# A change to a kernel

A Trainium2 kernel in raw Bass. Each change is traced through the code before it is run; then its result is given, and at the end why.

## The inputs

From the reference program:

~~~python
D_MODEL = 1024
BATCH = 1
SEQ = 512
DEPTH = 1
D_RWKV = D_MODEL
RWKV_HEAD = 64
RWKV_HEADS = D_RWKV // RWKV_HEAD
LORA_W = 64
LORA_A = 64
LORA_G = 128
DECAY_SCALE = math.exp(-0.5)
GN_EPS = 64e-5
D_CONV = D_MODEL
CONV_WIDTH = 31
N_EXPERTS = 64
TOP_K = 8
N_GROUPS = 8
TOPK_GROUPS = 4
D_EXPERT = 256
D_SHARED = 256
ROUTED_SCALE = 2.5
MOE_BLOCK = 1024
N_BRANCH = 2
LN_EPS = 1e-5
RW_SPLITS = (D_RWKV, D_RWKV, D_RWKV, LORA_W, LORA_W, LORA_A, LORA_A, LORA_G)
RW_COLS = sum(RW_SPLITS)
P_TOTAL = RW_COLS + 2 * D_CONV + N_BRANCH * D_MODEL
kernel_name = "hybrid_rwkv7_conformer_moe_encoder"
_drawn_inputs = setup_inputs
def setup_inputs(seed: int = 0) -> dict:
    key = jax.random.key(seed)
    ks = iter(jax.random.split(key, 48))
    L, D, E, F, Fs = DEPTH, D_MODEL, N_EXPERTS, D_EXPERT, D_SHARED
    beta = (8.0 * DEPTH) ** -0.25
    nrm = lambda shape, s: jax.random.normal(next(ks), shape, jnp.float32) * s
    uni = lambda shape, lo, hi: jax.random.uniform(next(ks), shape, jnp.float32, lo, hi)
    gain = lambda shape: 1.0 + nrm(shape, 0.05)
    return {
        "x": nrm((BATCH, SEQ, D), 1.0),
        "c": nrm((BATCH, D), 1.0),
        "ada_w": nrm((L, D, 6 * D), 0.5 * D ** -0.5),
        "ada_b": nrm((L, 6 * D), 0.02),
        "w_in": nrm((L, D, P_TOTAL), D ** -0.5),
        "shift_mu": uni((L, 2, RW_COLS), 0.0, 0.5),
        "w0": uni((L, 2, D_RWKV), -5.0, 1.0),
        "w_up": nrm((L, 2, LORA_W, D_RWKV), 0.1),
        "a0": nrm((L, 2, D_RWKV), 0.2),
        "a_up": nrm((L, 2, LORA_A, D_RWKV), 0.5 * LORA_A ** -0.5),
        "g_up": nrm((L, LORA_G, D_RWKV), LORA_G ** -0.5),
        "k_k": 0.85 + nrm((L, D_RWKV), 0.05),
        "k_a": gain((L, D_RWKV)),
        "r_k": nrm((L, RWKV_HEADS, RWKV_HEAD), 0.1),
        "lnx_w": gain((L, D_RWKV)),
        "lnx_b": nrm((L, D_RWKV), 0.02),
        "conv_w": nrm((L, CONV_WIDTH, D_CONV), CONV_WIDTH ** -0.5),
        "conv_b": nrm((L, D_CONV), 0.02),
        "cnorm_w": gain((L, D_CONV)),
        "cnorm_b": nrm((L, D_CONV), 0.02),
        "cpw_w": nrm((L, D_CONV, D), beta * D_CONV ** -0.5),
        "cpw_b": nrm((L, D), 0.02),
        "gate_b": nrm((L, N_BRANCH, D), 0.1),
        "w_o": nrm((L, D, D), beta * D ** -0.5),
        "ln1_w": gain((L, D)),
        "ln1_b": nrm((L, D), 0.02),
        "router_w": nrm((L, D, E), D ** -0.5),
        "router_b": nrm((L, E), 0.01),
        "exp_gate": nrm((L, E, D, F), D ** -0.5),
        "exp_up": nrm((L, E, D, F), D ** -0.5),
        "exp_down": nrm((L, E, F, D), beta * F ** -0.5),
        "sh_gate": nrm((L, D, Fs), D ** -0.5),
        "sh_up": nrm((L, D, Fs), D ** -0.5),
        "sh_down": nrm((L, Fs, D), beta * Fs ** -0.5),
        "ln2_w": gain((L, D)),
        "ln2_b": nrm((L, D), 0.02),
    }
def setup_inputs(seed=0):
    import zlib
    import numpy as np
    out = dict(_drawn_inputs(seed))
    spreads = {}
    factors = {'lnx_b': 2.804, 'conv_b': 2.867, 'cnorm_b': 3.016, 'ln2_b': 2.943, 'cnorm_w': 2.823}
    for name, (base, spread) in spreads.items():
        noise = np.random.default_rng([zlib.crc32(name.encode()), seed]).standard_normal(out[name].shape)
        drawn = base * np.exp(spread * noise) if base else spread * noise
        out[name] = __import__('jax').numpy.asarray(drawn.astype(out[name].dtype))
    for name, factor in factors.items():
        out[name] = (out[name] * factor).astype(out[name].dtype)
    return out
~~~

## The kernel

This version passes the check below. Parts that the changes do not touch are left out, as marked.

~~~python
from contextlib import ExitStack
import math
import concourse.bass as bass
from concourse import mybir
F32 = mybir.dt.float32
I32 = mybir.dt.int32
F32R = mybir.dt.float32r
ALU = mybir.AluOpType
ACT = mybir.ActivationFunctionType
AX_X = mybir.AxisListType.X
P = 128
T = 512
D = 1024
KC = D // P
TT = T // P
CW = 31
PAD = CW // 2
LN_EPS = 1e-5
RW_COLS = 3 * D + 4 * 64 + 128
# ... lines 20 to 22 left out
def hold(pool, sem, value, held):
    pool.wait_ge(sem, value)
    pool.sem_inc(held, 1)
class Chain:
    def __init__(self, eng, sem, held=None):
        self.eng, self.sem, self.n, self.trip, self.held = eng, sem, 0, 0, held
# ... lines 29 to 33 left out
    def mark(self, ins):
        ins.then_inc(self.sem, 1)
        self.n += 1
    def wait(self, but=0):
        if self.held is None:
            self.eng.wait_ge(self.sem, self.trip + self.n - but)
        else:
            hold(self.eng, self.sem, self.trip + self.n, self.held)
# ... lines 42 to 44 left out
class Scope:
# ... lines 46 to 51 left out
    def sb(self, name, shape, dt=F32):
        return self.ctx.enter_context(self.nc.sbuf_tensor(f"{self.stage}_{name}", list(shape), dt))
    def ps(self, name, shape=(P, 512)):
        return self.ctx.enter_context(self.nc.psum_tensor(f"{self.stage}_{name}", list(shape), F32))
    def sem(self, name):
        self.sems.append(self.nc.alloc_semaphore(f"{self.stage}_{name}"))
        return self.sems[-1]
# ... lines 59 to 63 left out
def scan_masks(nc, g, ch, mlow, mup, mg):
    sum64, mean64, cmask = (g[n] for n in ("sum64", "mean64", "cmask"))
    def keep(ap, base, pattern, mult, op=ALU.is_ge):
# ... lines 67 to 95 left out
    for name, wide in (("mlow", mlow), ("mup", mup)):
        narrow = g[name]
        ch(nc.gpsimd.tensor_tensor(narrow[:], wide[:, 0:below, 0:half], wide[:, 0:below, half:C], ALU.add))
        for at in (C, C + half):
            ch(nc.gpsimd.tensor_tensor(narrow[:], narrow[:], wide[:, 0:below, at:at + half], ALU.add))
# ... lines 101 to 105 left out
def columns(vec, n=KC):
    return vec.rearrange("(k p) -> p k", p=P)
N_COLS, N_PAR = 6, 7
def modulation_and_norm(nc, g, x, c, ada_w, ada_b, shift_mu, conv_w, conv_b, cnorm_w, cnorm_b, cpw_b, gate_b,
                        w0, a0, k_k, k_a, r_k, lnx_w, lnx_b, w_in):
    with ExitStack() as ctx:
        s = Scope(nc, ctx, "mod")
        GROUP = 512
        NG = 2 * D // GROUP
# ... lines 115 to 117 left out
        prow, rrow, cwr = s.sb("prow", [P, P]), s.sb("rrow", [P, P]), g["inb0"][0:CW].rearrange("p a t -> p (a t)")[:, 0:D]
        xs = g["wo0"][:].rearrange("p k n -> p (k n)").rearrange("p (t d) -> p t d", t=TT)
        xn = xs
        ccol = s.sb("ccol", [P, KC])
        bcol = s.sb("bcol", [P, 2, KC])
        mod = s.sb("mod", [P, 2, KC])
# ... lines 124 to 134 left out
        part_done = s.sem("part_done")
        tp = [s.ps(f"tp{i}") for i in range(4)]
        x_in, c_in, w_high = s.sem("x_in"), s.sem("c_in"), s.sem("w_high")
        w_pre = [s.sem(f"w_pre{n}") for n in range(RAW)]
        mod_cols, tp_high, col_done = s.sem("mod_cols"), s.sem("tp_high"), s.sem("col_done")
        aw_in = [s.sem(f"aw_in{i}") for i in range(NG)]
        silu_done, mod_done, var_done, std_done, xn_done, tp_done, tp_used, dve, masks = (s.sem(n) for n in (
            "silu_done mod_done var_done std_done xn_done tp_done tp_used dve masks".split()))
        rows_in, rows_turned, rows_read = s.sem("rows_in"), s.sem("rows_turned"), s.sem("rows_read")
# ... lines 144 to 147 left out
        def _(sp):
            sp.dma_start(ccol[:], columns(c[0])).then_inc(c_in, 16)
            sp.dma_start(xs[:], x[0].rearrange("(n p) d -> p n d", p=P)).then_inc(x_in, 16)
# ... lines 151 to 159 left out
        def _(act):
            def load_rows(to, at, vec):
                n = vec.shape[0]
                act.dma_start(to[at:at + n], vec).then_inc(rows_in, 16)
# ... lines 164 to 168 left out
            for n, vec in enumerate((conv_b, cnorm_w, cnorm_b, cpw_b)):
# ... lines 170 to 172 left out
            load_rows(prow, BIAS_ROW, split(ada_b[0, 0:2 * D]))
# ... lines 174 to 183 left out
            nc.scalar.activation(std[:], mv[:, :, 1], ACT.Sqrt, bias=g["eps"][:, 0:1]).then_inc(std_done, 1)
# ... lines 185 to 197 left out
        def _(pe):
            def turn(k):
                for t in range(TT):
                    ins = nc.tensor.transpose(tp[k % 4][:, t * P:(t + 1) * P], xn[:, t, k * P:(k + 1) * P], g["ident"][:])
                ins.then_inc(tp_done, 1)
# ... lines 203 to 230 left out
            for k in range(4):
                turn(k)
# ... lines 233 to 236 left out
            for k in range(4, KC):
                pe.wait_ge(tp_used, k - 3)
                turn(k)
        @block.vector
        def _(v):
# ... lines 242 to 263 left out
            for t in range(TT):
                for h in range(2):
                    ch.mark(nc.vector.bn_stats(stats[:, t, h, :], xs[:, t, h * 512:(h + 1) * 512]))
# ... lines 267 to 271 left out
            for t in range(TT):
                nc.vector.tensor_scalar(xn[:, t, :], xs[:, t, :], mv[:, t, 0:1], rstd[:, t:t + 1],
# ... lines 274 to 280 left out
            def u_of(h):
                cs = slice(4 * h, 4 * h + 4)
                v.wait_ge(col_done, 2 * (h + 1))
                nc.vector.scalar_tensor_tensor(mod[:, 1, cs], mc[h][:, 4:8], 1.0, bcol[:, 1, cs], ALU.add, ALU.add).then_inc(mod_cols, 1)
                nc.vector.tensor_tensor(mod[:, 0, cs], mc[h][:, 0:4], bcol[:, 0, cs], ALU.add).then_inc(mod_cols, 1)
                v.wait_ge(mod_cols, 2 * (h + 1))
                for k in range(4 * h, 4 * h + 4):
                    v.wait_ge(tp_done, k + 1)
                    nc.vector.tensor_scalar(u1[:, k], tp[k % 4][:], mod[:, 1, k:k + 1], mod[:, 0, k:k + 1],
# ... lines 290 to 312 left out
RAW, SPLIT, BANKS_P, N_ST = 5, 4, 5, 4
MOD_AFTER = list(range(20, 44, 3))
def weight_tile(w_in, cpw_w, n):
# ... lines 316 to 318 left out
    at = TILE0[kind] + i
    return w_in[0].rearrange("(k p) n -> p k n", p=P)[:, :, at * P:(at + 1) * P]
# ... lines 321 to 334 left out
def projections_and_conv(nc, g, ada_w, ada_b, w_in, cpw_w, w_up, a_up):
    with ExitStack() as ctx:
# ... lines 337 to 350 left out
        MG = 4 * D // KC
# ... lines 352 to 362 left out
        bank = [s.ps(f"bank{i}") for i in range(BANKS_P)]
        pstat, pmod, prow = s.ps("pstat"), s.ps("pmod"), s.ps("prow")
        w_at = [s.sem(f"w_at{i}") for i in range(RAW)]
        aw_at = [s.sem(f"aw_at{i}") for i in range(2)]
        stored = [s.sem(f"stored{i}") for i in range(N_ST)]
        taken = [s.sem(f"taken{i}") for i in range(BANKS_P)]
# ... lines 369 to 371 left out
        S = {n: s.sem(n) for n in names}
        keeps = [n for n, (kind, _) in enumerate(TILES) if kind not in ("ha", "hb", "gb")]
        slot_of = {n: (q % N_ST, q // N_ST) for q, n in enumerate(keeps)}
# ... lines 375 to 383 left out
        def _(sp):
# ... lines 385 to 388 left out
            def load_mod(c):
                if c >= 2:
                    sp.wait_ge(S["mod_done"], c - 1)
                sp.dma_start(aw[:, c % 2], ada_w[0, :, 2 * D + c * MG:2 * D + (c + 1) * MG].rearrange("(k p) n -> p k n", p=P)) \
# ... lines 393 to 399 left out
            def load_scan():
# ... lines 401 to 411 left out
                for d in range(2):
                    for w, up in enumerate((w_up, a_up)):
                        sp.dma_start(wst0[HEADS[d if w == 0 else 1 - d], w], up[0, d, :, 0:P]).then_inc(S["wst_in"], 16)
            sp.dma_start(brow[:], ada_b[0, 2 * D:].rearrange("(r p) -> r p", p=MG)).then_inc(S["brow_in"], 16)
            for n in range(RAW, N + RAW + 3):
# ... lines 417 to 429 left out
                if m == N_U:
                    sp.wait_ge(S["mrow_done"], 1)
                    sp.dma_start(g["mod"][0, 2 * D:].rearrange("(r p) -> r p", p=MG), mrow[:]).then_inc(S["mod_out"], 16)
# ... lines 433 to 467 left out
        def _(pe):
            def product(n):
# ... lines 470 to 474 left out
                for k in range(KC):
# ... lines 476 to 479 left out
                    for m, (a, x) in enumerate(((w_hi, u_hi), (w_lo, u_hi), (w_hi, u_lo))):
                        ins = nc.tensor.matmul(bank[b][:], a[:, slot, k], x[:, k], start=(k == 0 and m == 0),
# ... lines 482 to 511 left out
            def low_rank(d):
# ... lines 513 to 519 left out
                for h in range(2):
                    ts = slice(h * T // 2, (h + 1) * T // 2)
                    for w, o in enumerate((pmod, prow)):
# ... lines 523 to 544 left out
        def _(act):
# ... lines 546 to 550 left out
            def evict(n):
                kind, i = TILES[n]
                src, out = bank[n % BANKS_P][:], taken[n % BANKS_P]
                act.wait_ge(S["tile_done"], n + 1)
                if kind == "hb":
                    if i >= 2:
                        wait_taken(act, n - 3)
                    nc.scalar.activation(sg[:, i % 2], src, ACT.Sigmoid).then_inc(out, 1)
                elif kind == "ga":
                    nc.scalar.activation(wait_stored(act, n), src, ACT.Sigmoid, bias=cols[:, 4, i:i + 1]).then_inc(out, 1)
                elif kind == "gb":
                    nc.scalar.activation(gb[:, i], src, ACT.Sigmoid, bias=cols[:, 5, i:i + 1]).then_inc(out, 1)
                elif kind in RKV or kind == "lora":
                    tile = TILE0[kind] + i
                    nc.scalar.activation(wait_stored(act, n), src, ACT.Copy, scale=mu[:, 2, tile:tile + 1]).then_inc(S["base_done"], 1)
# ... lines 566 to 574 left out
            def root():
                act.wait_ge(S["var_done"], 1)
                nc.scalar.activation(rs[:], pstat[:], ACT.Sqrt, bias=g["eps"][:, 0:1]).then_inc(S["std_done"], 1)
            def silu(ks):
                for k in ks:
                    act.wait_ge(S["nrm"], k + 1)
                    nc.scalar.activation(hc[:, k], hc[:, k], ACT.Silu, scale=cols[:, 1, k:k + 1], bias=cols[:, 2, k:k + 1]) \
# ... lines 582 to 588 left out
            def squares_kk():
                act.wait_ge(S["inb_in"], 48)
                act.wait_ge(S["mod_done"], KC)
                nc.scalar.activation(kk0, inb0[:, 1], ACT.Copy, scale=par[:, 0, 4:5]).then_inc(S["kk_done"], 1)
                nc.scalar.activation(sq2, inb0[:, 1], ACT.Square, scale=par[:, 0, 4:5]).then_inc(S["kk_sq"], 1)
# ... lines 594 to 597 left out
            def tanh_parts(d):
                act.wait_ge(S["zw"], 2 * d + 2)
                nc.scalar.activation(tw[d], pmod[:], ACT.Tanh, scale=0.5, bias=par[:, 0, d:d + 1]).then_inc(S["th"], 1)
                nc.scalar.activation(ta[d], prow[:], ACT.Tanh, scale=0.5, bias=par[:, 0, 2 + d:3 + d]).then_inc(S["th"], 1)
            def exps(d):
# ... lines 603 to 608 left out
                nc.scalar.activation(Ls[d], Ls[d], ACT.Exp, scale=-1.0).then_inc(S["exps"], 1)
            for n in range(N):
# ... lines 611 to 620 left out
                if n == 4 * KC:
                    act.wait_ge(S["lora_in"], 64)
                    nc.scalar.activation(lo[:, 2], lo[:, 2], ACT.Sigmoid).then_inc(S["lo_tanh"], 1)
                if n == E_CONV + 2:
                    squares_kk()
                if n == E_CONV + 4:
                    root()
# ... lines 628 to 643 left out
        def _(v):
            ch = Chain(v, S["taps"])
            progress = [0]
            def low(n):
                if n >= SPLIT:
                    v.wait_ge(S["w_high"], n - SPLIT + 1)
                nc.vector.tensor_tensor(w_lo[:, n % SPLIT], w[:, n % RAW], w_hi[:, n % SPLIT].bitcast(F32), ALU.subtract) \
                  .then_inc(S["w_low"], 1)
            def evict(n):
                kind, i = TILES[n]
                src, out = bank[n % BANKS_P], taken[n % BANKS_P]
# ... lines 655 to 669 left out
            def taps(count):
                for _ in range(count):
                    q, at = divmod(progress[0], 2 * CW)
                    j, k = at // 2, 2 * q + at % 2
                    progress[0] += 1
                    if at == 0:
# ... lines 676 to 680 left out
                    else:
                        ch.wait(0 if at == 2 * CW - 1 else 1)
# ... lines 683 to 709 left out
            for n in range(2, SPLIT):
                low(n)
            for n in range(N + 1):
# ... lines 713 to 716 left out
                if SPLIT <= n + 3 < N:
                    low(n + 3)
# ... lines 719 to 742 left out
def constants(nc, g):
    with ExitStack() as ctx:
        s = Scope(nc, ctx, "const")
        ms, done = s.sem("ms"), s.sem("done")
        block = ctx.enter_context(nc.Block())
        @block.gpsimd
        def _(pool):
# ... lines 750 to 754 left out
            nc.gpsimd.memset(g["mean1024"][:], 1.0 / D).then_inc(done, 1)
# ... lines 756 to 761 left out
PAIRS = D // P
# ... lines 763 to 804 left out
def rwkv(nc, g, w_up, a_up, g_up, w_o):
    plan = BankPlan()
    with ExitStack() as ctx:
# ... lines 808 to 821 left out
        GC = g["GC"]
# ... lines 823 to 841 left out
        full = [s.sem(f"full{i}") for i in range(N_BANKS)]
        free = [s.sem(f"free{i}") for i in range(N_BANKS)]
        names = """gst_ready kk_sq kk_done th logw rated scanned edone exps kk_rn normed kb_ready qr_ready masks e0_done start_ready
            ra_ready sx_ready t_full tn_ready tt_ready s_full s_ready ys_done y_full y_read rkk bon_done gm_done cent squared scaled
            merged wo_in vchain pchain""".split()
        S = {n: s.sem(n) for n in names}
        in_ready, wst_ready = ([s.sem(f"{n}{i}") for i in range(2)] for n in ("in_ready", "wst_ready"))
        fin_ready = [s.sem(f"fin_ready{i}") for i in range(3)]
# ... lines 850 to 861 left out
        def after(eng, sem, count):
            if count > 0:
                eng.wait_ge(sem, count)
# ... lines 865 to 878 left out
        def _(sp):
            sp.sem_inc(in_ready[0], 48)
            sp.sem_inc(wst_ready[0], 64)
            def load_inputs(p):
# ... lines 883 to 889 left out
                for d in range(2):
                    for w, up in enumerate((w_up, a_up)):
# ... lines 892 to 925 left out
        def _(pool):
# ... lines 927 to 1011 left out
            def level_masks():
                for d, (low, high) in enumerate(((mlow, mup), (mup, mlow))):
                    last = mj[d][:, STEPS]
                    ch.mark(nc.gpsimd.memset(last, 0.0))
                    for b in range(2):
                        at = side[:, b:b + 1]
                        ch.mark(nc.gpsimd.tensor_scalar(mj[d][:, 0, b], high[:, 0], at, -1.0, ALU.mult, ALU.mult))
                        for twice in range(2):
                            ch.mark(nc.gpsimd.tensor_scalar(mz[d][:, twice, b], high[:, 0], at, -1.0, ALU.mult, ALU.mult))
                        ch.mark(nc.gpsimd.tensor_scalar(mj[d][:, 1:STEPS, b], low[:, 1:STEPS], at, -1.0, ALU.mult, ALU.mult))
# ... lines 1022 to 1053 left out
        def _(pe):
# ... lines 1055 to 1115 left out
            def turn(name, J):
                if not job(J):
                    return
                p, d = divmod(J, 2)
                if name == "TV":
                    pe.wait_ge(in_ready[p % 2], 48 * (p // 2 + 1))
                else:
                    pe.wait_ge(S["qr_ready" if name == "TQ" else "kb_ready"], J + 1)
                o = begin(name, J)
                for i in range(QUAD):
                    ns = slice(2 * i, 2 * i + 2)
                    src = {"TV": inb[p % 2][:, 2, i * P:(i + 1) * P], "TQ": flat(QRI[d][:, 0, ns]), "TK": flat(KB[d][:, 0, ns]),
                           "TB": flat(KB[d][:, 1, ns])}[name]
                    ins = nc.tensor.transpose(o[:, i * P:(i + 1) * P], src, g["ident"][:])
                end(ins, name, J)
# ... lines 1131 to 1140 left out
            def load_start(J):
# ... lines 1142 to 1146 left out
                for c in range(2):
                    for q, src in enumerate((T0s[J % 2], Tts[J % 2])):
# ... lines 1149 to 1195 left out
            def value_sums(J, at):
# ... lines 1197 to 1199 left out
                if at == 0:
# ... lines 1201 to 1208 left out
                of_y, of_s = at, 1 - at
                for i in range(QUAD):
                    for h in range(2):
                        n, c = QUAD * h + i, 2 * i + of_y
                        cs, ks = slice(c * C, (c + 1) * C), HEADS[of_y]
                        ins = add(ybank[HEADS[h], cs], Vtm[ks, n], MKs[d][ks, n, 1], d == 0 and at == 0 and i == 0)
                    for h in range(2):
# ... lines 1216 to 1219 left out
                        ins = add(sbank[HEADS[h], cs], Kt[ks, n], Vtm[ks, n],
                                  at == 0 and i == (0 if order(d)[NCH - 1] != of_s else 1))
                ins.then_inc(S["ys_done"], 1)
            def applied_sums(J, at):
# ... lines 1224 to 1229 left out
                pe.wait_ge(S["ys_done"], 4 * J + 2 + at)
                of_y, of_s = at, 1 - at
# ... lines 1232 to 1242 left out
                ins.then_inc(S["ys_done" if at == 0 else "s_full"], 1)
# ... lines 1244 to 1268 left out
            for p in range(-2, PAIRS + 1):
# ... lines 1270 to 1277 left out
                turn("TQ", J)
                value_sums(J - 1, 1)
                off_product(J, 2)
                turn("TV", J)
# ... lines 1282 to 1302 left out
                turn("TB", J)
                turn("TK", J)
# ... lines 1305 to 1318 left out
                turn("TQ", J + 1)
# ... lines 1320 to 1334 left out
                turn("TB", J + 1)
                step_inverse(J + 1, 5)
                state(J, 6)
                turn("TK", J + 1)
# ... lines 1339 to 1345 left out
        def _(act):
            def squares(p):
# ... lines 1348 to 1351 left out
                nc.scalar.activation(kk[p % 2][:], inb[p % 2][:, 1], ACT.Copy, scale=par[:, p, 4:5]).then_inc(S["kk_done"], 1)
                if ("SS", 2 * p - 2) in plan.place:
                    wait_full(act, "SS", 2 * p - 2)
                nc.scalar.activation(sq2[:], inb[p % 2][:, 1], ACT.Square, scale=par[:, p, 4:5]).then_inc(S["kk_sq"], 1)
            def tanh_parts(q):
# ... lines 1357 to 1362 left out
                nc.scalar.activation(tw[:], o[:, 0], ACT.Tanh, scale=0.5, bias=par[:, p, d:d + 1])
                now_read(nc.scalar.activation(ta[:], o[:, 1], ACT.Tanh, scale=0.5, bias=par[:, p, 2 + d:3 + d]), "ZW", q)
                wait_read(act, "ZW", q)
                act.sem_inc(S["th"], 1)
            def exps(q):
# ... lines 1368 to 1373 left out
                nc.scalar.activation(eN[:], Ls[:], ACT.Exp, scale=-1.0)
# ... lines 1375 to 1400 left out
            def next_state(J, n):
# ... lines 1402 to 1405 left out
                nc.scalar.activation(Sb[:, (n + 1) % 2], sbank[:, c * C:(c + 1) * C], ACT.Copy,
                                     scale=GC[:, J % 4, c:c + 1]).then_inc(S["s_ready"], 1)
# ... lines 1408 to 1417 left out
            def deviation_root(p):
                if pair(p):
                    after(act, S["scaled"], p)
                    now_read(nc.scalar.activation(rstd[:], wait_full(act, "VAR", 2 * p), ACT.Sqrt, bias=g["eps"][:, 1:2]), "VAR", 2 * p)
# ... lines 1422 to 1438 left out
            def copy_values(J):
                if job(J):
# ... lines 1441 to 1443 left out
                    now_read(nc.scalar.activation(W[:, :, 1], middle(o).rearrange("p (n t) -> p n t", n=NCH), ACT.Copy, scale=-1.0), "MV", J)
# ... lines 1445 to 1525 left out
        def _(v):
# ... lines 1527 to 1617 left out
            def merge(p, part):
# ... lines 1619 to 1621 left out
                if part == 0:
                    after(v, S["merged"], p)
                    nc.vector.tensor_tensor(yn[:], yf[p % 2][:], rstd[:], ALU.mult).then_inc(S["scaled"], 1)
                elif part == 1:
                    v.wait_ge(S["bon_done"], p + 1)
                    v.wait_ge(S["scaled"], p + 1)
# ... lines 1628 to 1698 left out
E = 64
# ... lines 1700 to 1709 left out
NBT = E + OVER
BIG = 1e30
NO_ROW = 65536
GRP, GCOLS = 3, 4
FIRST_OWN, OWN = 7, 4
ON_PE = 5
def row_of(vec):
    return vec.partition_broadcast(P)
def mix_and_route(nc, g, x, w_o, ln1_w, ln1_b, router_w, router_b, sh_gate, sh_up, sh_down, exp_gate, exp_up):
    with ExitStack() as ctx:
        s = Scope(nc, ctx, "mix")
        wo = [g["wo0"], s.sb("wo1", [P, KC, 512])]
        rows = s.sb("rows", [P, 5, D])
# ... lines 1723 to 1729 stand in the diff
        rw = s.sb("rw", [P, KC, E])
        rb = s.sb("rb", [P, E])
        shw = s.sb("shw", [P, KC, 2, F_EXP])
        hT = g["u1T"][:, 0:2]
        hs = s.sb("hs", [P, 2, T])
        sc = s.sb("sc", [P, TT, E])
        sel = s.sb("sel", [P, TT, E])
        m8 = s.sb("m8", [P, TT, GROUPS, 8])
        gsx = s.sb("gsx", [P, TT, 12])
        t8 = s.sb("t8", [P, TT, 8])
        gr = s.sb("gr", [P, TT, 12])
        er = s.sb("er", [P, TT, E])
        A = s.sb("A", [P, TT, E])
# ... lines 1743 to 1745 left out
        before = s.sb("before", [P, P])
# ... lines 1747 to 1753 left out
        nb = s.sb("nb", [E, 1])
        nbr = s.sb("nbr", [E, P])
        M = s.sb("M", [E, OVER])
        ci = s.sb("ci", [E, 1])
        spare = [s.ps(f"bank{i}") for i in range(6)]
        bank = spare[0:4] + [g["mixed"][:, 0], g["mixed"][:, 1]] + spare[4:6]
        out_bank = {(0, 0): bank[4], (1, 0): bank[5], (0, 1): bank[0], (1, 1): bank[1],
                    (2, 0): bank[2], (2, 1): bank[3], (3, 0): bank[6], (3, 1): bank[7]}
        (u2_normed, scaled, x_in, rows_in, sh_in, mixed, mix_read, var1, std1, u2_ready, tp_done, tp_read, u2_out, cols_set,
         rt_in, h_done, gate_read, up_read, shd_in, sh_silu, logit, score, sel_done, dve, consts, a_ready,
         pos_done, pos_read, cnt_done, nb_ready, ci_done, m_ready, eb_done, x1_out, pc, acc_sem, row1) = (s.sem(n) for n in (
             """u2_normed scaled x_in rows_in sh_in mixed mix_read var1 std1 u2_ready tp_done tp_read u2_out cols_set
# ... lines 1766 to 1772 stand in the diff
            for q in range(2):
                sp.dma_start(wo[1][:, 4 * q:4 * q + 4], w_o[0][q * 512:(q + 1) * 512, 512:D].rearrange("(k p) n -> p k n", p=P)) \
                  .then_inc(wo_in[q], 16)
            mod = g["mod"][0]
            sp.dma_start(rows[:, 0], row_of(mod[2 * D:3 * D])).then_inc(residual_in, 16)
# ... lines 1778 to 1783 stand in the diff
            sp.dma_start(shw[:, :, 1], sh_up[0].rearrange("(k p) n -> p k n", p=P)).then_inc(sh_in, 16)
            for t in range(TT):
                sp.wait_ge(u2_ready, t + 1)
                sp.dma_start(g["u2d"][t * P:(t + 1) * P], xs[:, t]).then_inc(u2_out, 16)
            sp.wait_ge(mixed, TT)
            raw0 = g["wo0"][:].rearrange("p (w k) n -> p w (k n)", w=2).rearrange("p w (k f) -> p w k f", f=F_EXP)
            for w, weights in enumerate((exp_gate, exp_up)):
                sp.dma_start(raw0[:, w], weights[0, 0].rearrange("(p k) f -> p k f", p=P)).then_inc(expert_in, 16)
            sp.dma_start(g["shd"], sh_down[0].rearrange("(c p) n -> p c n", p=P)).then_inc(shd_in, 16)
            sp.wait_ge(u2_out, 16 * TT)
            sp.wait_ge(shd_in, 16)
            sp.wait_ge(expert_in, 32)
        @block.gpsimd
        def _(pool):
# ... lines 1798 to 1807 left out
            nc.gpsimd.iota(iob[:], pattern=[[1, E]], base=0, channel_multiplier=0,
                           allow_small_or_imprecise_dtypes=True).then_inc(consts, 1)
            nc.gpsimd.iota(place[:], pattern=[[1, P]], base=1, channel_multiplier=0,
                           allow_small_or_imprecise_dtypes=True).then_inc(cols_set, 1)
            for n, step in ((0, 1), (GCOLS, TOP_K)):
                nc.gpsimd.iota(cols[:, :, n], pattern=[[0, TT]], base=0, channel_multiplier=step,
                               allow_small_or_imprecise_dtypes=True).then_inc(cols_set, 1)
                nc.gpsimd.iota(cols[:, :, n + 1], pattern=[[step * P, TT]], base=0, channel_multiplier=0,
                               allow_small_or_imprecise_dtypes=True).then_inc(cols_set, 1)
                nc.gpsimd.memset(cols[:, :, n + 2], -float(NO_ROW)).then_inc(cols_set, 1)
            pool.wait_ge(cols_set, 7)
            nc.gpsimd.tensor_copy(g["place"][:], place[:]).then_inc(consts, 1)
            for q in range(SLOTS):
# ... lines 1821 to 1827 stand in the diff
        def _(pe):
            def mix(t, h, first=0):
                for k in range(first, KC):
                    if (t, h) == (0, 1) and k % 4 == 0:
                        pe.wait_ge(wo_in[k // 4], 16)
                    ins = nc.tensor.matmul(out_bank[t, h][:], g["u1T"][:, k, t * P:(t + 1) * P], wo[h][:, k],
                                           start=(k == 0), stop=(k == KC - 1))
                return ins
            for t in range(2):
                mix(t, 0, KC - 1)
            mix(2, 0)
            for t in range(2):
                mix(t, 1).then_inc(mixed, 1)
# ... lines 1841 to 1864 stand in the diff
                    ins = nc.tensor.matmul(bank[4 + 2 * f + w][:], shw[:, k, w, f * P:(f + 1) * P], u2T[:, k],
                                           start=(k == 0), stop=(k == KC - 1))
                ins.then_inc(h_done, 1)
            for w in range(2):
                shared_up(0, w)
            pe.wait_ge(consts, 4 + SLOTS)
            pe.wait_ge(a_ready, TT)
            for t in range(TT):
                ins = nc.tensor.matmul(bank[2][0:E, 0:1], A[:, t], ones[:, 0:1], start=(t == 0), stop=(t == TT - 1))
            ins.then_inc(cnt_done, 1)
            for t in range(TT):
                o = bank[3][:, t * E:(t + 1) * E]
                for i in range(t):
                    nc.tensor.matmul(o, ones[:], A[:, i], start=(i == 0), stop=False)
                nc.tensor.matmul(o, before[:], A[:, t], start=(t == 0), stop=True).then_inc(pos_done, 1)
            shared_up(1, 0)
            pe.wait_ge(nb_ready, 1)
            nc.tensor.matmul(bank[0][0:E, 0:1], upto[0:E, 0:E], nb[:], start=True, stop=True).then_inc(ci_done, 1)
            shared_up(1, 1)
            pe.wait_ge(m_ready, 1)
            nc.tensor.matmul(bank[1][:, 0:OVER], ones[0:E], M[:], start=True, stop=True)
            nc.tensor.matmul(bank[1][:, E:E + OVER], nbr[:], M[:], start=True, stop=True)
# ... lines 1887 to 1898 stand in the diff
        @block.vector
        def _(v):
            ch = Chain(v, dve)
            v.wait_ge(residual_in, 16)
            ch(nc.vector.tensor_scalar(rows[:, 0], rows[:, 0], 1.0, None, ALU.add))
            v.wait_ge(x_in, 16)
            def norm(src, dst, n):
                for h in range(2):
                    ch.mark(nc.vector.bn_stats(st[:, h], src[:, h * 512:(h + 1) * 512]))
                ch.wait()
                nc.vector.bn_aggr(mv[:], st[:]).then_inc(var1, 1)
                v.wait_ge(std1, n + 1)
                ch(nc.vector.reciprocal(rstd[:, n:n + 1], rstd[:, n:n + 1]))
                return nc.vector.tensor_scalar(dst, src, mv[:, 0:1], rstd[:, n:n + 1], ALU.subtract, ALU.mult)
            for t in range(TT):
                v.wait_ge(mixed, t + 1)
                for h in range(2):
                    hs_ = slice(h * 512, (h + 1) * 512)
                    nc.vector.tensor_tensor(tmp[:, hs_], out_bank[t, h][:], rows[:, 0, hs_], ALU.mult).then_inc(mix_read, 1)
                v.wait_ge(mix_read, 2 * t + 2)
                ch(nc.vector.scalar_tensor_tensor(xs[:, t], xs[:, t], ALPHA, tmp[:], ALU.mult, ALU.add))
                ch(norm(xs[:, t], tmp[:], 2 * t))
# ... lines 1921 to 1936 stand in the diff
                v.wait_ge(score, t + 1)
                ch(nc.vector.tensor_tensor(sel[:, t], sc[:, t], rb[:], ALU.add))
                for q in range(GROUPS):
                    ch.mark(nc.vector.max(m8[:, t, q], sel[:, t, q * PER_GROUP:(q + 1) * PER_GROUP]))
                ch.wait()
                ch(nc.vector.tensor_tensor(gsx[:, t, 4:12], m8[:, t, :, 0], m8[:, t, :, 1], ALU.add))
                ch(nc.vector.max(t8[:, t], gsx[:, t]))
                ch(nc.vector.match_replace(gr[:, t], t8[:, t], gsx[:, t], -BIG))
                ch(nc.vector.tensor_scalar(gr[:, t], gr[:, t], -BIG / 2, -BIG, ALU.is_gt, ALU.mult))
                gv = gr[:, t, 4:12].unsqueeze(2).broadcast_to([P, GROUPS, PER_GROUP])
                ch(nc.vector.tensor_tensor(sel[:, t].rearrange("p (q n) -> p q n", q=GROUPS),
                                           sel[:, t].rearrange("p (q n) -> p q n", q=GROUPS), gv, ALU.add))
                ch(nc.vector.max(t8[:, t], sel[:, t]))
# ... lines 1950 to 1952 left out
                ch(nc.vector.tensor_tensor(wgt[:, t], sc[:, t], A[:, t], ALU.mult))
# ... lines 1954 to 1957 left out
            def shared_product(f):
                v.wait_ge(h_done, 2 * f + 2)
                v.wait_ge(sh_silu, f + 1)
                nc.vector.tensor_tensor(hT[:, f], hs[:, f], bank[5 + 2 * f][:], ALU.mult).then_inc(up_read, 1)
# ... lines 1962 to 1964 left out
            for j in range(3):
                ch.mark(nc.vector.tensor_scalar(cnt[:, j:j + 1], bank[2][0:E, 0:1], float(P * (j + 1)), None, ALU.is_gt))
# ... lines 1967 to 1969 left out
            for t in range(TT):
                v.wait_ge(pos_done, TT)
                nc.vector.scalar_tensor_tensor(g["pos"][:, :, t], bank[3][:, t * E:(t + 1) * E], 1.0, A[:, t],
# ... lines 1973 to 1983 left out
            ch(nc.vector.tensor_copy(ci[:], bank[0][0:E, 0:1]))
# ... lines 1985 to 1989 left out
            ch.mark(nc.vector.tensor_scalar(g["table"][0:1, E:NBT], bank[1][0:1, 0:OVER], float(E - 1), None, ALU.min))
            ch.mark(nc.vector.tensor_scalar(g["table"][0:1, NBT:NBT + 1], bank[1][0:1, P:P + 1], float(E - 1), None, ALU.add))
            ch(nc.vector.tensor_tensor(g["c0"][:, E:NBT], place[:, 0:OVER], bank[1][:, E:E + OVER], ALU.subtract))
            ch(nc.vector.tensor_scalar(g["c0"][:, E:NBT], g["c0"][:, E:NBT], float(P), None, ALU.mult))
def moe(nc, g, exp_gate, exp_up, exp_down, ln2_w, ln2_b):
    with ExitStack() as ctx:
# ... lines 1996 to 2000 left out
        wd = [s.sb(f"wd{p}", [P, 2, D]) for p in range(SLOTS)]
        xg = [s.sb(f"xg{p}", [P, D]) for p in range(SLOTS)]
        x_hi, x_lo = (s.sb(n, [P, KC, P], F32R) for n in ("x_hi", "x_lo"))
        S_ = s.sb("S", [P, TT, P], BF16)
# ... lines 2005 to 2007 left out
        y = [s.sb(f"y{p}", [P, D]) for p in range(SLOTS)]
# ... lines 2009 to 2015 left out
        g_in, u_in, d_in, gathered, scattered = ([s.sem(f"{n}{p}") for p in range(SLOTS)] for n in (
            "g_in", "u_in", "d_in", "gathered", "scattered"))
        (s_built, i_done, i_ready, x_zero, x_turned, x_high, x_split, w_high, w_split, h_done, silu_done, hm_done,
         h_turned, h_read, d_done, y0_read, y1_read, dch, held, rows_in) = (s.sem(n) for n in (
# ... lines 2020 to 2037 left out
        def _(sp):
# ... lines 2039 to 2062 left out
            for n, vec in enumerate((g["mod"][0][5 * D:6 * D], ln2_w[0], ln2_b[0])):
# ... lines 2064 to 2111 left out
        def _(pe):
# ... lines 2113 to 2125 left out
            def hidden(b, p):
                pe.wait_ge(x_split, 2 * b + 2)
                pe.wait_ge(hm_done, b + 1)
                for k in range(KC):
                    if k % 2 == 0:
                        pe.wait_ge(w_split, 4 * b + k // 2 + 1)
                    for n, (a, w) in enumerate(((x_hi, w_hi), (x_hi, w_lo), (x_lo, w_hi))):
# ... lines 2133 to 2148 left out
            for sem in (hm_done, y0_read, y1_read):
                pe.sem_inc(sem, 1)
# ... lines 2151 to 2176 left out
        def _(act):
# ... lines 2178 to 2195 left out
            def read_y(b, q, n):
# ... lines 2197 to 2199 left out
                nc.scalar.activation(y[q][:, 0:512], pY[0][:], ACT.Copy, scale=val[:, bass.ds(b, 1), 2]).then_inc(y0_read, 1)
# ... lines 2201 to 2220 left out
        def _(v):
            ch = Chain(v, dch)
            def match(b, q):
                e = expert(v, b)
                ch.mark(nc.vector.tensor_copy(g["rhs"][:, q, :, FIRST_OWN:FIRST_OWN + OWN], g["own"][:, e].rearrange("p a t c -> p (a t) c")))
                ch(nc.vector.tensor_scalar(pos[:], g["pos"][:, e].rearrange("p a t -> p (a t)"),
                                           g["c0"][:, bass.ds(b, 1)], None, ALU.subtract))
                for t in range(TT):
                    ins = nc.vector.tensor_scalar(S_[:, t], g["place"][:], pos[:, t:t + 1], None, ALU.is_equal)
                    if t < TT - 1:
                        ch.mark(ins)
                ch.wait()
                ins.then_inc(s_built, 1)
            def rows(b, q):
                v.wait_ge(i_done, b + 1)
                ch(nc.vector.tensor_reduce(val[:, bass.ds(b, 1)].rearrange("p a c -> p (a c)"), pI[:, 0:GRP * GCOLS].rearrange("p (a c) -> p a c", a=GRP), AX_X, ALU.add))
                nc.vector.tensor_scalar(idx[q][:], val[:, bass.ds(b, 1), 0], float(NO_ROW), None, ALU.add).then_inc(i_ready, 1)
            def low(b, p):
                for c in range(4):
                    ks = slice(2 * c, 2 * c + 2)
                    v.wait_ge(w_high, 4 * b + c + 1)
                    nc.vector.tensor_tensor(w_lo[p][:, ks].rearrange("p k w f -> p w k f"), raw[p][:, :, ks],
                                            w_hi[p][:, ks].rearrange("p k w f -> p w k f").bitcast(F32), ALU.subtract) \
                      .then_inc(w_split, 1)
            def x_low(b):
                for h in range(2):
                    v.wait_ge(x_high, 2 * b + h + 1)
                    nc.vector.tensor_tensor(x_lo[:, 4 * h:4 * h + 4], pX[h][:].rearrange("p (k t) -> p k t", k=4),
                                            x_hi[:, 4 * h:4 * h + 4].bitcast(F32), ALU.subtract).then_inc(x_split, 1)
            def product(b):
                v.wait_ge(silu_done, b + 1)
                nc.vector.tensor_tensor(hm[:], hs[:], pH[:, F_EXP:2 * F_EXP], ALU.mult).then_inc(hm_done, 1)
            def read_y(b, q, n):
                v.wait_ge(scattered[q], 16 * n + 16)
# ... lines 2255 to 2265 stand in the diff
                match(3, 1)
                low(1, 1)
                product(0)
                x_low(1)
                rows(3, 1)
            def body(b, p, i):
                ch.enter(b - 1, 7)
                match(b + 3, 1 - p)
                low(b + 1, 1 - p)
                product(b)
                x_low(b + 1)
                rows(b + 3, 1 - p)
                read_y(b - 1, 1 - p, i + (p - 1))
                assert ch.n - ch.start == ch.length, ch.n - ch.start
# ... lines 2280 to 2289 left out
def last_norm(nc, g, out):
    with ExitStack() as ctx:
        s = Scope(nc, ctx, "last")
        rows = g["last_rows"]
        yb = s.sb("yb", [P, TT, TOP_K, D])
# ... lines 2295 to 2298 left out
        bank = [s.ps(f"bank{i}") for i in range(8)]
        (normed, scaled, last_ready, var_done, std_done, ready, out_ready, stored, dve, summed, paired) = (s.sem(n) for n in (
            "normed scaled last_ready var_done std_done ready out_ready stored dve summed paired").split())
        yb_in = [s.sem(f"yb_in{n}") for n in range(2 * TT)]
# ... lines 2303 to 2317 left out
        def _(pe):
            for t in range(TT):
                for h in range(2):
                    for f in range(2):
                        nc.tensor.matmul(bank[2 * t + h][:], g["u1T"][:, f, t * P:(t + 1) * P],
                                         g["shd"][:, f, h * 512:(h + 1) * 512], start=(f == 0), stop=False)
            for t in range(TT):
                pe.wait_ge(yb_in[2 * t], 16)
                for h in range(2):
                    for k in range(ON_PE):
                        ins = nc.tensor.matmul(bank[2 * t + h][:], g["ident"][:], yb[:, t, k, h * 512:(h + 1) * 512],
# ... lines 2329 to 2331 left out
        def _(act):
            for t in range(TT):
                act.wait_ge(var_done, t + 1)
                nc.scalar.activation(rstd[:, t:t + 1], mv[:, t, 1:2], ACT.Sqrt, bias=g["eps"][:, 0:1]).then_inc(std_done, 1)
                act.wait_ge(ready, t + 1)
                nc.scalar.activation(acc[:, t], acc[:, t], ACT.Identity, scale=rstd[:, t:t + 1], bias=shift[:, t:t + 1]) \
                  .then_inc(normed, 1)
        @block.vector
        def _(v):
            ch = Chain(v, dve)
            for t in range(TT):
# ... lines 2343 to 2348 left out
                for h in range(2):
                    v.wait_ge(summed, 2 * t + h + 1)
                    hs = slice(h * 512, (h + 1) * 512)
                    ch.mark(nc.vector.tensor_tensor(acc[:, t, hs], acc[:, t, hs], bank[2 * t + h][:], ALU.add))
                ch.wait()
                ch(nc.vector.tensor_tensor(acc[:, t], acc[:, t], rows[:, 0], ALU.mult))
                ch(nc.vector.scalar_tensor_tensor(acc[:, t], g["x1"][:, t], ALPHA, acc[:, t], ALU.mult, ALU.add))
# ... lines 2356 to 2365 left out
            ch(nc.vector.tensor_tensor(acc[:, t], acc[:, t], rows[:, 1], ALU.mult))
            nc.vector.tensor_tensor(acc[:, t], acc[:, t], rows[:, 2], ALU.add).then_inc(last_ready, 1)
        @block.gpsimd
        def _(pool):
            def shift_rows(t):
                pool.wait_ge(normed, t + 1)
                nc.gpsimd.tensor_tensor(acc[:, t], acc[:, t], rows[:, 1], ALU.mult).then_inc(scaled, 1)
                pool.wait_ge(scaled, t + 1)
                nc.gpsimd.tensor_tensor(acc[:, t], acc[:, t], rows[:, 2], ALU.add).then_inc(out_ready, 1)
# ... lines 2375 to 2383 left out
def hybrid_encoder_layer(nc, a, out):
    with ExitStack() as ctx:
        ctx.enter_context(nc.allow_non_contiguous_dma("columns of parameters"))
        def sb(name, shape, dt=F32):
            return ctx.enter_context(nc.sbuf_tensor(name, shape, dt))
# ... lines 2389 to 2397 left out
        for name, shape in (("mod", (1, MODS * D)), ("rkv", (3, KC, P, T)), ("lora", (3, P, T)), ("gate", (2, KC, P, T)),
                            ("yb", (KC, P, T)), ("u2d", (T, D)), ("ybuf", (T * TOP_K, D))):
            g[name] = nc.dram_tensor(f"scratch_{name}", shape, F32, kind="Internal").ap()
        with ExitStack() as until_mixed:
            with ExitStack() as until_scan:
# ... lines 2403 to 2410 left out
                pre, at = g["pre"], 0
                for name, shape in (("QRI0", (3, NCH, C)), ("QRI1", (3, NCH, C)), ("KB0", (2, NCH, C)), ("KB1", (2, NCH, C)),
                                    ("kd", (2, T)), ("sq", (T,)), ("kk0", (T,))):
                    size = math.prod(shape)
                    part = pre[:, at:at + size]
                    g[name] = (part if len(shape) == 1 else part.rearrange("p (a b) -> p a b", a=shape[0]) if len(shape) == 2 else
                               part.rearrange("p (n a c) -> p n a c", n=shape[0], a=shape[1]))
                    at += size
# ... lines 2419 to 2427 left out
                g["mixed"] = until_mixed.enter_context(nc.psum_tensor("mixed", [P, 2, 512], F32))
                rwkv(nc, g, *[a[n] for n in ("w_up", "a_up", "g_up", "w_o")])
            g["shd"] = g["u1T"][:, 4:8].rearrange("p (c k) t -> p c (k t)", c=2)
            g["x1"] = sb("x1", [P, TT, D])
# ... lines 2432 to 2439 left out
        g["last_rows"] = sb("last_rows", [P, 3, D])
        moe(nc, g, *[a[n] for n in ("exp_gate", "exp_up", "exp_down", "ln2_w", "ln2_b")])
        last_norm(nc, g, out)
def kernel(**inputs):
# ... lines 2444 to 2452 left out
    out = nc.dram_tensor("out", (1, T, D), F32, kind="ExternalOutput").ap()
# ... lines 2454 to 2456 left out
~~~

## The check

Each version is built for the chip and then run in the instruction-level simulator with its race detector on. The run must end, and the outputs must be finite and agree with the reference within bounds. A version can fail by a data race, a semaphore race, a deadlock, NaN or inf, wrong values, a read of memory that it has not written, or a refusal by the build. The simulator fills memory that was never written with NaN and refuses most reads of bytes that still belong to an earlier tile.

## Change 1, to the kernel above

~~~diff
--- before.py
+++ after.py
@@ -1723,7 +1723,8 @@
         xs = s.sb("x", [P, TT, D])
         u2T = s.sb("u2T", [P, KC, T])
         tmp = s.sb("tmp", [P, D])
-        u2n = s.sb("u2n", [P, 2, D])
+        u2n = s.sb("u2n", [P, 3, D])
+        uc = s.sb("uc", [P, 2, KC])
         st = s.sb("st", [P, 2, 6])
         mv = s.sb("mv", [P, 2])
         rstd = s.sb("rstd", [P, 2 * TT])
@@ -1766,7 +1767,7 @@
          rt_in h_done gate_read up_read shd_in sh_silu logit score sel_done dve consts a_ready
          pos_done pos_read cnt_done nb_ready ci_done m_ready eb_done x1_out pc acc_sem row1""").split())
         wo_in = [s.sem(f"wo_in{q}") for q in range(2)]
-        residual_in, expert_in = s.sem("residual_in"), s.sem("expert_in")
+        residual_in, expert_in, uc_in, uc_ready = (s.sem(n) for n in ("residual_in", "expert_in", "uc_in", "uc_ready"))
         block = ctx.enter_context(nc.Block())
         @block.sync
         def _(sp):
@@ -1778,6 +1779,8 @@
             sp.dma_start(xs[:], x[0].rearrange("(n p) d -> p n d", p=P)).then_inc(x_in, 16)
             for n, vec in enumerate((ln1_w[0], ln1_b[0], mod[4 * D:5 * D], mod[3 * D:4 * D])):
                 sp.dma_start(rows[:, 1 + n], row_of(vec)).then_inc(rows_in, 16)
+            for n, at in enumerate((4, 3)):
+                sp.dma_start(uc[:, n], columns(mod[at * D:(at + 1) * D])).then_inc(uc_in, 16)
             sp.dma_start(rw[:], router_w[0].rearrange("(k p) n -> p k n", p=P)).then_inc(rt_in, 16)
             sp.dma_start(rb[:], row_of(router_b[0])).then_inc(rt_in, 16)
             sp.dma_start(shw[:, :, 0], sh_gate[0].rearrange("(k p) n -> p k n", p=P)).then_inc(sh_in, 16)
@@ -1821,7 +1824,7 @@
                 nc.gpsimd.tensor_copy(g["rhs"][:, q], cols[:]).then_inc(consts, 1)
             for t in range(TT):
                 pool.wait_ge(u2_normed, t + 1)
-                nc.gpsimd.tensor_tensor(xs[:, t], u2n[:, t % 2], rows[:, 3], ALU.mult).then_inc(scaled, 1)
+                nc.gpsimd.tensor_tensor(xs[:, t], u2n[:, t % 3], rows[:, 3], ALU.mult).then_inc(scaled, 1)
                 pool.wait_ge(scaled, t + 1)
                 nc.gpsimd.tensor_tensor(xs[:, t], xs[:, t], rows[:, 4], ALU.add).then_inc(u2_ready, 1)
         @block.tensor
@@ -1841,24 +1844,36 @@
             mix(2, 1).then_inc(mixed, 1)
             mix(3, 0)
             mix(3, 1).then_inc(mixed, 1)
-            pe.wait_ge(mix_read, 2 * TT)
-            for t in range(TT):
-                pe.wait_ge(u2_ready, t + 1)
+            def turn(t):
+                pe.wait_ge(u2_normed, t + 1)
+                pe.wait_ge(mix_read, 4)
                 for h in range(2):
                     n = 2 * t + h
                     if n >= 2:
-                        pe.wait_ge(tp_read, n - 1)
+                        pe.wait_ge(tp_read, 4 * (n - 1))
                     for k in range(4):
-                        ins = nc.tensor.transpose(bank[n % 2][:, k * P:(k + 1) * P], xs[:, t, (4 * h + k) * P:(4 * h + k + 1) * P],
+                        ins = nc.tensor.transpose(bank[n % 2][:, k * P:(k + 1) * P], u2n[:, t % 3, (4 * h + k) * P:(4 * h + k + 1) * P],
                                                   g["ident"][:])
                     ins.then_inc(tp_done, 1)
-            pe.wait_ge(tp_read, 2 * TT)
-            pe.wait_ge(rt_in, 32)
-            for t in range(TT):
+            def score_bank(t):
+                return bank[2 if t < TT - 1 else 3][:, t * E:(t + 1) * E]
+            def scores(t):
+                pe.wait_ge(tp_read, 8 * (t + 1))
+                pe.wait_ge(rt_in, 32)
+                pe.wait_ge(mix_read, 6)
                 for k in range(KC):
-                    ins = nc.tensor.matmul(bank[2][:, t * E:(t + 1) * E], u2T[:, k, t * P:(t + 1) * P], rw[:, k],
+                    ins = nc.tensor.matmul(score_bank(t), u2T[:, k, t * P:(t + 1) * P], rw[:, k],
                                            start=(k == 0), stop=(k == KC - 1))
                 ins.then_inc(logit, 1)
+            turn(0)
+            turn(1)
+            turn(2)
+            scores(0)
+            scores(1)
+            scores(2)
+            turn(3)
+            scores(3)
+            pe.wait_ge(mix_read, 2 * TT)
             pe.wait_ge(sh_in, 32)
             def shared_up(f, w):
                 for k in range(KC):
@@ -1887,12 +1902,27 @@
             nc.tensor.matmul(bank[1][:, P:P + 1], nbr[:], ones[0:E, 0:1], start=True, stop=True).then_inc(eb_done, 1)
         @block.scalar
         def _(act):
-            for n in range(2 * TT):
+            def root(n):
                 act.wait_ge(var1, n + 1)
                 nc.scalar.activation(rstd[:, n:n + 1], mv[:, 1:2], ACT.Sqrt, bias=g["eps"][:, 0:1]).then_inc(std1, 1)
+            def scale_turned(t):
+                for h in range(2):
+                    n = 2 * t + h
+                    act.wait_ge(tp_done, n + 1)
+                    for k in range(4 * h, 4 * h + 4):
+                        nc.scalar.activation(u2T[:, k, t * P:(t + 1) * P], bank[n % 2][:, (k % 4) * P:(k % 4 + 1) * P], ACT.Identity,
+                                             scale=uc[:, 0, k:k + 1], bias=uc[:, 1, k:k + 1]).then_inc(tp_read, 1)
+            for n in range(2):
+                root(n)
+            act.wait_ge(uc_ready, 1)
+            for t in range(1, TT):
+                root(2 * t)
+                root(2 * t + 1)
+                scale_turned(t - 1)
+            scale_turned(TT - 1)
             for t in range(TT):
-                act.wait_ge(logit, TT)
-                nc.scalar.activation(sc[:, t], bank[2][:, t * E:(t + 1) * E], ACT.Sigmoid).then_inc(score, 1)
+                act.wait_ge(logit, t + 1)
+                nc.scalar.activation(sc[:, t], bank[2 if t < TT - 1 else 3][:, t * E:(t + 1) * E], ACT.Sigmoid).then_inc(score, 1)
             for f in range(2):
                 act.wait_ge(h_done, 2 * f + 1)
                 nc.scalar.activation(hs[:, f], bank[4 + 2 * f][:], ACT.Silu).then_inc(sh_silu, 1)
@@ -1921,16 +1951,14 @@
                 if t == 0:
                     v.wait_ge(rows_in, 64)
                     ch.mark(nc.vector.tensor_scalar(rows[:, 3], rows[:, 3], 1.0, None, ALU.add))
+                    v.wait_ge(uc_in, 32)
+                    nc.vector.tensor_scalar(uc[:, 0], uc[:, 0], 1.0, None, ALU.add).then_inc(uc_ready, 1)
                 ch(nc.vector.tensor_tensor(tmp[:], tmp[:], rows[:, 1], ALU.mult))
                 ch(nc.vector.tensor_tensor(g["x1"][:, t], tmp[:], rows[:, 2], ALU.add))
-                if t >= 2:
-                    v.wait_ge(u2_ready, t - 1)
-                norm(g["x1"][:, t], u2n[:, t % 2], 2 * t + 1).then_inc(u2_normed, 1)
-            for n in range(2 * TT):
-                t, h = n // 2, n % 2
-                v.wait_ge(tp_done, n + 1)
-                nc.vector.tensor_copy(u2T[:, 4 * h:4 * h + 4, t * P:(t + 1) * P],
-                                      bank[n % 2][:].rearrange("p (k t) -> p k t", k=4)).then_inc(tp_read, 1)
+                if t >= 3:
+                    v.wait_ge(u2_ready, t - 2)
+                    v.wait_ge(tp_done, 2 * (t - 2))
+                norm(g["x1"][:, t], u2n[:, t % 3], 2 * t + 1).then_inc(u2_normed, 1)
             v.wait_ge(rt_in, 32)
             v.wait_ge(consts, 4 + SLOTS)
             for t in range(TT):
@@ -2255,11 +2283,12 @@
                 v.wait_ge(d_done, 2 * b + 6)
                 ch.mark(nc.vector.tensor_scalar(sidx[q][:], val[:, bass.ds(b, 1), 1], float(NO_ROW), None, ALU.add))
                 nc.vector.tensor_scalar(y[q][:, 512:D], pY[1][:], val[:, bass.ds(b, 1), 2], None, ALU.mult).then_inc(y1_read, 1)
-            for b in range(2):
-                match(b, b)
-                rows(b, b)
+            match(0, 0)
+            rows(0, 0)
+            low(0, 0)
+            match(1, 1)
+            rows(1, 1)
             match(2, 0)
-            low(0, 0)
             x_low(0)
             rows(2, 0)
             def first():
~~~

### Trace

1. The hunks, in order.
   - `u2n` grows from `[P, 2, D]` to `[P, 3, D]`, and `uc [P, 2, KC]` is new.
   - Semaphores `uc_in` and `uc_ready` are new.
   - SP loads `uc` from `mod` chunks 4 and 3.
   - Pool reads `u2n[:, t % 3]`.
   - PE transposes `u2n` instead of `xs` into banks 0 and 1. It interleaves `turn` with `scores`, and token tile 3 scores into bank 3.
   - ACT takes over the move to `u2T`, with scale and bias, and increments `tp_read` 8 times per tile.
   - DVE prepares `uc[:, 0]`, drops its copy loop, and guards slot reuse with `u2_ready` and `tp_done`.
   - In `moe`, DVE's `low(0, 0)` moves ahead of `match(1, 1)`.

2. Space. Growth is 4096 + 64 bytes per partition. The printed mix tiles come to about 117 KiB, and `u1T`, `wo0` and `x1` add 48 KiB. The rest is left out, so the total cannot be formed, but nothing printed puts it near 208 KiB. Two more semaphores join about 41 in this stage, while the `rwkv` stage allocates more.

3. `uc` contents. `columns(mod[4D:5D])` gives partition p, column k = element 128k + p. `u2T[:, k]` holds feature 128k + p on partition p, so scale and bias match. `uc[:, 0]` gets +1, as `rows[:, 3]` does, and `uc[:, 1]` is chunk 3, as `rows[:, 4]` is. The computed value is (1 + m4)·u2n + m3, the same formula as Pool's, with at most one rounding of difference. Who writes before the read? Two DMAs give `uc_in` 32, DVE waits for the full 32 and increments `uc_ready`, and ACT waits for 1. The DMA of `uc[:, 1]` is therefore ordered before ACT as well. The element-wise load falls under `allow_non_contiguous_dma`.

4. Can ACT and DVE block each other at t = 0? DVE's norm 0 needs `std1` 1 from `root(0)`. DVE then adds to `uc` and runs norm 1, which needs `root(1)`. ACT issues both roots before `act.wait_ge(uc_ready, 1)`, and that increment precedes norm 1. No cycle.

5. PE, first trips. All mixes are issued before `turn(0)`. `turn(0)` needs `u2_normed` 1 and `mix_read` 4. The fourth increment is DVE's read of `out_bank[1, 1]`, bank 1; bank 0 was the second. DVE reaches tile 1 without any transpose. Transposes n = 0 and 1 go to banks 0 and 1 and raise `tp_done` to 2.

6. Middle trips. `turn(1)`, n = 2, waits `tp_read` 4, which is ACT's four reads of bank 0 for n = 0; n = 3 waits 8. `scale_turned(0)` comes after `root(2)` and `root(3)`, which need DVE tile 1 only. `turn(2)`, n = 4, waits 12, all reads of n = 2; n = 5 waits 16. `scale_turned(1)` follows `root(5)`, which needs DVE tile 2, and that has no transpose wait. The bank reuse counts fit 4(n − 1).

7. Last trips, checked for a cycle. DVE tile 3 waits `u2_ready` 1 and `tp_done` 2, both from tile 0. `root(6)` and `root(7)` then complete, and `scale_turned(2)` needs `tp_done` 6 from `turn(2)`. `scores(2)` waits `tp_read` 24, which that provides. `turn(3)` waits 20 and 24, and `scale_turned(3)` takes `tp_read` to 32, which `scores(3)` awaits. The chain is acyclic.

8. Is `u2n` slot 0 overwritten too early? Tile 3 writes slot 0. Its readers are Pool's multiply for tile 0, finished before `u2_ready` 1, and the eight transposes of `turn(0)`, finished at `tp_done` 2. The two DVE waits close both. Tiles 0 to 2 use fresh slots.

9. Scores in PSUM. Tiles 0 to 2 use bank 2, columns 0 to 191, and tile 3 uses bank 3, columns 192 to 255. Banks 2 and 3 held mix tile 2, read by `mix_read` 6, which `scores` waits for. Each `start` clears bits only, and earlier groups of the bank are already complete, so their data stays.

10. Question: ACT now waits only `logit >= t + 1`. Can it read bank 2 columns 0:64 while PE writes 64:192 of that bank? The Trainium skill's PSUM page says such a pairing raises an error even at disjoint columns. ACT reaches that read only after `scale_turned(TT - 1)`, which waits `tp_done` 7 and 8. Those come from `turn(3)`, issued on PE after `scores(2)`. The TensorE page states that matmuls complete in program order, so bank 2 is quiet by then. Of the two score banks, only bank 3 may be being written, and its read waits `logit` 4.

11. Later users. `shared_up` writes banks 4 to 7 after `mix_read` 8 and reads `u2T` after `tp_read` 32. Counts go to bank 2 and positions to bank 3 after `a_ready` 4, which depends on all four score reads through `score`. Banks 0 and 1 are reused after `tp_read` 32 and `nb_ready` or `m_ready`.

12. Removed waits. DVE no longer waits `tp_done` 8, but it reads no transposed bank either; its next PSUM reads wait `pos_done`, `h_done` and the like. PE no longer waits `u2_ready`, and it no longer reads `xs`. SP still waits `u2_ready` before storing `xs`. The rows[:, 3] increment is marked and is waited for by the following `ch(...)` before `u2_normed` 1, so Pool sees it.

13. Operands. ACT Identity with `[P, 1]` scale and bias, fp32 from PSUM to SBUF, is the form `last_norm` uses too. The transpose reads an fp32 SBUF slice of 128 columns.

14. `moe` prologue. `low` marks nothing in the chain, so `ch.n` is unchanged. It writes `w_lo[0]`, first used here. It waits `w_high` 1 to 4 from ACT, whose prologue is left out. Could ACT's first splits depend on `match(1, 1)` or `match(2, 0)`? The split takes raw expert weights, not gathered rows, and DVE's printed orders consume `low` before `x_low`. The deciding lines are not shown, so a small deadlock risk stays.

15. Weighing. No printed line yields a failure. The riskiest new access is ACT's read of bank 2 under the weaker `logit` wait, closed by `act.wait_ge(tp_done, n + 1)` for n = 7 with PE order. The remaining doubts are the unseen ACT order in `moe` and the space total. The version is expected to pass.

Verdict before the run: it passes the check (chance of passing: 87 in 100).

### Result

The version passed the check. It also gave the right result on a Trainium2 chip.

## Why change 1 passed

A near version failed with a data race:

~~~text
PsumBankConflict: PSUM bank conflict (core 0): PE WRITE(mix_bank2) and the earlier Activation READ(mix_bank2) both use PSUM bank 4, partitions 0-31, and nothing orders them: the earlier instruction is Activation instruction #885 and engine PE is only synchronized with Activation instructions through #882.
Prior Instruction I-14269 : ACT Activation wait:S[mix_logit]>=3 out=[dt.float32@mix_sc_set+128:[[256, 128], [1, 64]]] in=[dt.float32@mix_bank2_set+128:[[512, 128], [1, 64]], 0, 1, 0] func=ActivationFunctionType.Sigmoid  update:S[mix_score]++1
[cut]
~~~

From that version to this one:

~~~diff
--- before.py
+++ after.py
@@ -1856,4 +1856,6 @@
                                                   g["ident"][:])
                     ins.then_inc(tp_done, 1)
+            def score_bank(t):
+                return bank[2 if t < TT - 1 else 3][:, t * E:(t + 1) * E]
             def scores(t):
                 pe.wait_ge(tp_read, 8 * (t + 1))
@@ -1861,5 +1863,5 @@
                 pe.wait_ge(mix_read, 6)
                 for k in range(KC):
-                    ins = nc.tensor.matmul(bank[2][:, t * E:(t + 1) * E], u2T[:, k, t * P:(t + 1) * P], rw[:, k],
+                    ins = nc.tensor.matmul(score_bank(t), u2T[:, k, t * P:(t + 1) * P], rw[:, k],
                                            start=(k == 0), stop=(k == KC - 1))
                 ins.then_inc(logit, 1)
@@ -1921,5 +1923,5 @@
             for t in range(TT):
                 act.wait_ge(logit, t + 1)
-                nc.scalar.activation(sc[:, t], bank[2][:, t * E:(t + 1) * E], ACT.Sigmoid).then_inc(score, 1)
+                nc.scalar.activation(sc[:, t], bank[2 if t < TT - 1 else 3][:, t * E:(t + 1) * E], ACT.Sigmoid).then_inc(score, 1)
             for f in range(2):
                 act.wait_ge(h_done, 2 * f + 1)
@@ -2287,6 +2289,6 @@
             match(1, 1)
             rows(1, 1)
+            match(2, 0)
             x_low(0)
-            match(2, 0)
             rows(2, 0)
             def first():
~~~

The tightest place is the router's PSUM. ACT now reads each score under `act.wait_ge(logit, t + 1)`, while PE still has `scores(3)` to write.

In the near version all four tiles scored into `bank[2]`. `scores(3)` waits `tp_read` 32, the last increment of `scale_turned(TT - 1)`. ACT then issues its Sigmoid reads for tiles 0, 1 and 2, whose `logit` counts are already met, and nothing makes PE wait for them. The message fits: the earlier reader, #885, has `wait:S[mix_logit]>=3`, and PE is synchronized only through #882, so the three reads lie beyond it. The printed part does not name the PE instruction, but the write must be `scores(3)`: `scores(0)` to `scores(2)` precede `turn(3)`, and the counts wait `a_ready` 4.

`score_bank` sends tile 3 to `bank[3]`, and ACT reads it there under `logit` 4. The reads of `bank[2]` follow `tp_done` 8, hence `turn(3)`, which PE issues after `scores(2)`; the TensorE page has matmuls complete in program order. The later counts in `bank[2]` wait `a_ready` 4, downstream of the scores.

The deciding rule, in the message and the PSUM page: two engines may not use one bank and quadrant unordered. The PSUM page adds that this holds even at disjoint columns. The simulator and the chip run both passed.

The trace in hindsight. The forecast was right. Step 10 decided it: bank 2 is quiet when ACT reads it, and of the two score banks only bank 3 may be in writing; step 11 adds the `a_ready` wait before the counts. Step 13 is false in "fp32 from PSUM to SBUF, is the form `last_norm` uses too": there `acc[:, t]` is the source, which Pool also multiplies, so it is not PSUM. Step 2's "about 117 KiB" is too high: the printed mix tiles sum to about 113 KiB, which does not change its conclusion. Step 14 left ACT's order in `moe` open and step 2 the space total, both on left-out lines; the pass settles that neither breaks this version.

To carry over. When a single wait for all PSUM results is split into one wait per tile, check every later write by the producer to the same bank, including other columns, against the consumer's earlier reads; a count that covers only the preceding copies does not order them.
